# A change to a kernel

A Trainium2 kernel in Tile. Each change is traced through the code before it is run; then its result is given, and at the end why.

## The inputs

From the reference program:

~~~python
D_MODEL = 1024
BATCH = 1
SEQ = 512
DEPTH = 1
HEAD_DIM = 64
MIX_WIDTH = D_MODEL
N_HEADS_A = (MIX_WIDTH // 2) // HEAD_DIM
N_HEADS_B = (MIX_WIDTH // 2) // HEAD_DIM
D_NOPE = HEAD_DIM
D_ROPE = HEAD_DIM // 2
KV_RANK = 2 * HEAD_DIM
V_DIM = HEAD_DIM
IDX_HEADS = 8
IDX_DIM = HEAD_DIM
TOPK_MAX = 256
Q_BLOCK = 128
DILATED_PATTERNS = ((128, 1), (512, 4), (2048, 16))
CROSS_HEADS = 4
CROSS_HEAD_DIM = D_MODEL // CROSS_HEADS
MEM_TOKENS = 256
D_FF = 4 * D_MODEL
ROPE_THETA = 10000.0
NORM_EPS = 1e-6
IN_SIZES = (N_HEADS_A * D_NOPE,
            N_HEADS_A * D_ROPE,
            KV_RANK,
            D_ROPE,
            IDX_HEADS * IDX_DIM,
            IDX_DIM,
            IDX_HEADS,
            3 * N_HEADS_B * HEAD_DIM)
IN_COLS = 512 + 256 + 128 + 32 + 512 + 64 + 8 + 1536 if D_MODEL == 1024 else int(np.sum(IN_SIZES))
DEPTH_2 = 2
GRID_W = 64
CTX_LEN = 256
MIX_WIDTH_2 = D_MODEL
S5_WIDTH = (3 * MIX_WIDTH_2) // 4
S5_H = 16
S5_P = 64
CONV_K = 3
def setup_inputs(seed=0):
    out = dict(first_inputs(seed))
    for name, value in second_inputs(seed + 1).items():
        if name != "x":
            out[name + "_2"] = value
    return out
def setup_inputs(seed=0):
    import zlib
    import numpy as np
    out = dict(_drawn_inputs(seed))
    spreads = {}
    factors = {'norm_mix_g': 3.369,
     'kv_norm_g': 8.0,
     'norm_cross_g': 8.0,
     'norm_mem_g': 8.0,
     'norm_mlp_g': 3.66,
     'norm_final_g': 3.396,
     'ctx_2': 64.0,
     'c_ctx_2': 64.0,
     'norm_g_2': 8.0,
     'ada_b_2': 3.788,
     's5_lam_re_2': 64.0,
     's5_lam_im_2': 38.976,
     's5_log_step_2': 55.712,
     's5_b_re_2': 48.64,
     's5_b_im_2': 45.264,
     's5_c_re_2': 51.76,
     's5_c_im_2': 54.728,
     's5_d_2': 7.582,
     's5_glu_w_2': 2.945,
     's5_glu_b_2': 42.579,
     'pool_scale_2': 40.98,
     'final_g_2': 7.983}
    for name, (base, spread) in spreads.items():
        noise = np.random.default_rng([zlib.crc32(name.encode()), seed]).standard_normal(out[name].shape)
        drawn = base * np.exp(spread * noise) if base else spread * noise
        out[name] = __import__('jax').numpy.asarray(drawn.astype(out[name].dtype))
    for name, factor in factors.items():
        out[name] = (out[name] * factor).astype(out[name].dtype)
    return out
~~~

## The kernel

This version passes the check below. Parts that the changes do not touch are left out, as marked.

~~~python
import math
from itertools import chain
import numpy as np
import concourse.bass as bass
import concourse.tile as tile
from concourse import bacc, mybir
from concourse._compat import with_exitstack
from concourse.bass_utils import run_bass_kernel_spmd
from concourse.masks import make_identity
F32 = mybir.dt.float32
F32R = mybir.dt.float32r
AF = mybir.ActivationFunctionType
OP = mybir.AluOpType
AX = mybir.AxisListType
PSUM = bass.MemoryType.PSUM
S = 512
D = 1024
NB = S // 128
NEG = -1e30
TAKEN = -3e38
def shape_constants():
    f = np.float32
    c = {}
    def rope_tables(d):
        inv = np.power(f(10000.0), -np.arange(0, d, 2, dtype=f) / f(d)).astype(f)
        ang = (np.arange(S, dtype=f)[:, None] * inv[None, :]).astype(f)
        cos, sin = np.cos(ang), np.sin(ang)
        return np.concatenate([cos, cos], 1), np.concatenate([-sin, sin], 1)
# ... lines 29 to 36 left out
    mult += (rel >= 0) & (rel % 16 == 0)
    with np.errstate(divide="ignore"):
        dm = np.where(mult > 0, 8.0 * np.log(np.maximum(mult, 1)), NEG)
    cm = np.where(rel >= 0, 0.0, NEG)
    c["k_masks"] = np.ascontiguousarray(np.concatenate([dm, cm], 1).astype(f))
    rr, cc = np.divmod(np.arange(S), 64)
    omega = np.power(f(10000.0), -np.arange(256, dtype=f) / f(256)).astype(f)
    ra = (rr.astype(f)[:, None] * omega).astype(f)
    ca = (cc.astype(f)[:, None] * omega).astype(f)
    c["k_pos"] = np.concatenate([np.sin(ra), np.cos(ra), np.sin(ca), np.cos(ca)], 1).astype(f)
    t = np.arange(S).reshape(64, 8).T.ravel()
    w = 2 * np.pi * (np.outer(t, t) % S) / S
    c["k_dft"] = np.stack([np.cos(w), np.sin(w)]).astype(f)
    j = np.arange(64)
    w = 2 * np.pi * (np.outer(j, j) % 64) / 64
    norm = 1.0 / math.sqrt(S * 64)
    eye2 = np.eye(2)
    c["k_chan"] = np.concatenate([np.kron(eye2, np.cos(w)) * norm, -np.kron(eye2, np.sin(w)) * norm], 1).astype(f)
    pool = np.zeros((4, NB, 128, 144))
    for g, win in enumerate((2, 4, 8, 16)):
        m = np.zeros((S, S))
        for q in range(S):
            lo, hi = max(q - win // 2, 0), min(q + win // 2, S)
            m[lo:hi, q] = 1.0 / (hi - lo)
            m[q, q] -= 1.0
        wide = np.zeros((S, S + 16))
# ... lines 63 to 67 left out
class Net:
    def __init__(self, ctx, tc, A):
        self.ctx, self.tc, self.nc, self.A = ctx, tc, tc.nc, A
        self.n = 0
    def nm(self, s):
        self.n += 1
        return f"{s}_{self.n}"
    def setup(self):
        ctx, tc, nc, A = self.ctx, self.tc, self.nc, self.A
        P = lambda name, bufs, **k: ctx.enter_context(tc.tile_pool(name=name, bufs=bufs, **k))
        self.const = P("const", 1)
# ... lines 79 to 84 left out
        self.ident = self.const.tile([128, 128], F32, name="ident")
        make_identity(nc, self.ident)
        self.mhalf = self.const.tile([128, 1], F32, name="mhalf")
# ... lines 88 to 90 left out
    def t4k(self, name):
        return self.t4.tile([128, D], F32, tag="t4", name=self.nm(name))
    def b8(self, name, shape, dtype=F32, pool=None):
        return (pool or self.big).tile(list(shape), dtype, tag="b8", name=self.nm(name))
    def wload(self, src, nk, cols, pool=False, tile=None, parts=1):
        nc = self.nc
        if not isinstance(cols[0], tuple):
            cols = [cols]
        n = sum(b - a for a, b in cols)
        raw = self.wp.tile([128, nk, n], F32, tag="raw", name=self.nm("raw"))
        tile = tile or (lambda what, *a: self.wp.tile(*a, tag=what, name=self.nm(what)))
        hi = tile("whi", [128, nk, n], F32R)
        lo = tile("wlo", [128, nk, n], F32R)
        for j in range(parts):
            u = slice(j * nk // parts, (j + 1) * nk // parts)
            o = 0
            for a, b in cols:
                nc.sync.dma_start(raw[:, u, o:o + b - a],
                                  src[u.start * 128:u.stop * 128, a:b].rearrange("(k p) n -> p k n", p=128))
                o += b - a
            nc.scalar.activation(hi[:, u], raw[:, u], AF.Copy)
            for k in range(u.start, u.stop, 2) if pool else ():
                nc.gpsimd.tensor_sub(lo[:, k:k + 2], raw[:, k:k + 2], hi[:, k:k + 2].bitcast(F32))
            if not pool:
                nc.vector.tensor_sub(lo[:, u], raw[:, u], hi[:, u].bitcast(F32))
        return hi, lo
    def bank(self, tag, bufs):
        return self.ps.tile([128, 512], F32, tag=tag, bufs=bufs, name=self.nm(tag))
    def mm(self):
        return self.bank("mm", 3)
    def trp(self):
        return self.bank("tr", 2)
    def behind(self, n=200):
        return self.tc.high_priority(offset=-n)
    def step(self):
        for side in self.sides:
            next(side, None)
    def after(self, n, f):
        self.late.append((n, f))
    def flush(self, all=False):
        late, self.late = self.late, []
        for n, f in late:
            if n == 1 or all:
                f()
            else:
                self.late.append((n - 1, f))
    def mm3(self, out, ks):
        nc = self.nc
        n = len(ks)
        for i, ((lh, ll), (rh, rl)) in enumerate(ks):
            nc.tensor.matmul(out, lh, rh, start=(i == 0), stop=False)
            nc.tensor.matmul(out, lh, rl, start=False, stop=False)
            nc.tensor.matmul(out, ll, rh, start=False, stop=(i == n - 1))
    def gemm_tok(self, hT, W, cols, evac, blocks=range(NB), pool=99, last=1, then=None, ready=()):
        nk = len(hT)
        nums = list(range(len(cols)))
        groups = [[n] for n in nums[:len(cols) - last]] + [nums[len(cols) - last:]]
        for g in groups:
            ws = [ready[n] if n < len(ready) else self.wload(W, nk, cols[n], n >= pool) for n in g]
            self.step()
            for i in blocks:
                for n, w in zip(g, ws):
                    c = cols[n]
                    self.tok(hT, w, i, c[0] if not isinstance(c[0], tuple) else c[0][0], evac)
                if then and g is groups[-1]:
                    then(i)
        if then:
            self.flush(True)
    def tok(self, hT, w, i, c, evac):
        wh, wl = w
        n = wh.shape[2]
        p = self.mm()[:, :n]
        t = slice(i * 128, i * 128 + 128)
        self.mm3(p, [((h[:, t], l[:, t]), (wh[:, k], wl[:, k])) for k, (h, l) in enumerate(hT)])
        self.flush()
        evac(i, c, n, p)
    def gemm_ch(self, hT, W, cols, evac, pool=99, first=0, ready=()):
        nk = len(hT)
        nt = hT[0][0].shape[1]
        nums = list(range(len(cols)))
        groups = ([(nums[:first], 2)] if first else []) + [([n], 1) for n in nums[first:]]
        for g, parts in groups:
            ws = [ready[n] if n < len(ready) else self.wload(W, nk, cols[n], n >= pool) for n in g]
            self.step()
            for q in range(parts):
                t = slice(q * nt // parts, (q + 1) * nt // parts)
                for n, (wh, wl) in zip(g, ws):
                    for m in range(wh.shape[2] // 128):
                        p = self.mm()[:, :nt // parts]
                        u = slice(m * 128, m * 128 + 128)
                        self.mm3(p, [((wh[:, k, u], wl[:, k, u]), (h[:, t], l[:, t])) for k, (h, l) in enumerate(hT)])
                        self.flush()
                        evac(cols[n][0] + m * 128, t, p)
    def row(self, ap, dst, queue=None):
        (queue or self.nc.gpsimd).dma_start(dst, bass.AP(tensor=ap.tensor, offset=ap.offset, ap=[[0, 128], [1, dst.shape[1]]]))
        return dst
    def rms(self, x, n, junk, eps=1e-6):
        nc = self.nc
        ss = self.sm.tile([128, 1], F32, tag="ss", name=self.nm("ss"))
        nc.scalar.activation(junk, x, AF.Square, scale=1.0 / math.sqrt(n), accum_out=ss)
        r = self.sm.tile([128, 1], F32, tag="rinv", name=self.nm("rinv"))
        nc.gpsimd.tensor_scalar(r, ss, eps, 1.0, op0=OP.add, op1=OP.mult)
        nc.gpsimd.tensor_tensor(r, r, self.mhalf, op=OP.pow)
        return r
    def new_T(self, what, nk=8, nt=S, pool=None):
        per = 2048 // nt
        g = [(self.b8(what + "h", (128, per, nt), F32R, pool), self.b8(what + "l", (128, per, nt), F32R, pool))
             for _ in range(nk // per)]
        return g, [(h[:, k], l[:, k]) for h, l in g for k in range(per)]
    def to_T(self, h, parts, i, perm=False):
        nc = self.nc
        t = slice(i * 128, i * 128 + 128)
        per = parts[0][0].shape[1]
        nk = per * len(parts)
        for k0 in range(0, nk, 4):
            p = self.trp().rearrange("p (k t) -> p k t", t=128)
            for k in range(4):
                nc.tensor.transpose(p[:, k], h[:, (k0 + k) * 128:(k0 + k + 1) * 128], self.ident)
            hi, lo = parts[k0 // per]
            k = k0 % per
            if perm:
                f = lambda a: a[:, k:k + 4].rearrange("p a (k c) -> p a c k", k=8)[:, :, i * 16:i * 16 + 16]
                self.split(p.rearrange("p a (c k) -> p a c k", k=8), f(hi), f(lo))
            else:
                self.split(p, hi[:, k:k + 4, t], lo[:, k:k + 4, t])
    def split(self, src, hi, lo):
        self.nc.scalar.activation(hi, src, AF.Copy)
        self.nc.vector.tensor_sub(lo, src, hi.bitcast(F32))
    def norm_T(self, x, g, hT, i, shift=None, perm=False, wait=0):
        nc = self.nc
        h = self.t4k("h")
        r = self.rms(x, D, h)
        nc.vector.scalar_tensor_tensor(h, x, r, g, op0=OP.mult, op1=OP.mult)
        if shift is not None:
            (nc.gpsimd if i < NB - 1 else nc.vector).tensor_add(h, h, shift)
        self.after(wait + 1, lambda: self.to_T(h, hT, i, perm))
        if not wait:
            self.flush()
    def gain_row(self, ap):
        return self.row(ap, self.t4k("gain"))
    def rope(self, src, dst, cos, sin, nh, d):
        nc = self.nc
        hd = d // 2
        n = nh * d
        t = self.t4k("rope")
        a = t[:, :n].rearrange("p (h d) -> p h d", d=d)
        b = t[:, 512:512 + n].rearrange("p (h d) -> p h d", d=d)
        nc.vector.tensor_mul(a, src, cos[:, None, :].to_broadcast([128, nh, d]))
        nc.vector.tensor_mul(b[:, :, :hd], src[:, :, hd:], sin[:, None, :hd].to_broadcast([128, nh, hd]))
        nc.vector.tensor_mul(b[:, :, hd:], src[:, :, :hd], sin[:, None, hd:].to_broadcast([128, nh, hd]))
        nc.vector.tensor_add(dst, a, b)
    def load_x(self, i):
        t = self.t4k("x")
        self.nc.sync.dma_start(t, self.A["x"][0, i * 128:(i + 1) * 128, :])
        return t
    def tr(self, srcs, dst, vec=False):
        nc = self.nc
        p = self.trp().rearrange("p (k t) -> p k t", t=128)[:, :len(srcs)]
        m = srcs[0].shape[1]
        for k, s in enumerate(srcs):
            nc.tensor.transpose(p[:m, k], s, self.ident)
        if vec:
            nc.vector.tensor_copy(dst, p[:m])
        else:
            nc.scalar.activation(dst, p[:m], AF.Copy)
    def proj(self):
        nc, A = self.nc, self.A
        W = A["w_in"][0]
# ... lines 259 to 263 left out
        hp, hT = self.new_T("hT")
# ... lines 265 to 268 left out
        latent = [((768, 928), (1440, 1512))]
        ws = [self.wload(W, 8, latent[0], True, parts=2)]
# ... lines 271 to 288 left out
        self.wi = [None] + [self.sm.tile([128, 8], F32, name=f"wi{i}", bufs=1) for i in range(1, NB)]
        def sbuf(p, n):
            t = self.t4k("pe")
            nc.scalar.activation(t[:, :n], p, AF.Copy)
            return t[:, :n]
# ... lines 294 to 305 left out
            def late():
                pp = self.trp()
                nc.tensor.transpose(pp[:, :128], ckv, self.ident)
                nc.tensor.transpose(pp[:32, 128:256], kr, self.ident)
                nc.tensor.transpose(pp[:, 256:384], t[:, 256:384], self.ident)
                nc.scalar.activation(kc.rearrange("p (a t) -> p a t", a=2)[:, :, ts[i]],
                                     pp.rearrange("p (a t) -> p a t", a=2)[:, :, :128], AF.Copy)
                for k in self.kaT:
                    nc.vector.tensor_copy(k[64:96, :, ts[i]], pp[:32, None, 128:256].to_broadcast([32, 4, 128]))
            self.after(1, late)
        def e_idx(i, c, n, p):
            if i == 0:
                return
            p = sbuf(p, n)
            t = self.t4k("qi")[:, :n]
            self.rope(R3(p, 64), R3(t, 64), c64[i], s64[i], 4, 64)
            h = (c - 928) // 128
            self.after(1, lambda: self.tr([t[:, :128], t[:, 128:]], qiT[i][:, h:h + 2]))
        self.gemm_tok(hT, W, latent, e_lat, ready=ws)
        self.gemm_tok(hT, W, cols(928, 1440, 256), e_idx, blocks=range(1, NB))
# ... lines 326 to 336 left out
        def e_b(dst, base):
            def f(i, c, n, p):
                h0 = (c - base) // 64
                t = self.t4k("qkb")[:, :256]
                self.rope(R3(sbuf(p, n), 64), R3(t, 64), c64[i], s64[i], 4, 64)
                self.step()
                self.after(1, lambda: self.tr([t[:, :128], t[:, 128:]], dst[:, h0 // 2:h0 // 2 + 2, ts[i]], vec=bool(i % 2)))
            return f
        def e_v(i, c, n, p):
            c -= 2536
            nc.scalar.activation(self.vb[:, i, c:c + n], p, AF.Copy)
            self.step()
        self.sides = [chain(*[self.index(i, qiT[i], iq[i][:, 512:]) for i in range(1, NB)])]
        self.gemm_tok(hT, W, cols(2024, 2536, 256), e_b(self.kbT, 2024), pool=0)
        self.gemm_tok(hT, W, cols(1512, 2024, 256), e_b(self.qbT, 1512), pool=0)
        self.gemm_tok(hT, W, cols(2536, 3048, 256), e_v, pool=0)
# ... lines 353 to 355 left out
        for _ in self.sides[0]:
# ... lines 357 to 370 left out
            def late():
                pp = self.trp().rearrange("p (k t) -> p k t", t=128)
                for k in range(2):
                    nc.tensor.transpose(pp[:, k], t[:, k * 128:(k + 1) * 128], self.ident)
                for k in range(2):
                    for q in range(4):
                        dst, src = self.qaT[k][64:96, q, ts[i]], pp[q * 32:q * 32 + 32, k]
                        if q % 2:
                            nc.vector.tensor_copy(dst, src)
                        else:
                            nc.scalar.activation(dst, src, AF.Copy)
            self.after(1, late)
        def e_qn(c, t, p):
            q, h = self.qaT[c // 256], c // 64 % 4
            nc.scalar.activation(q[:64, h], p[:64], AF.Copy)
            nc.vector.tensor_copy(q[:64, h + 1], p[64:])
        self.gemm_tok(hT, W, [(512, 768)], e_qr, pool=0)
        self.gemm_ch(hT, W, cols(0, 512, 256), e_qn, pool=0)
# ... lines 389 to 391 left out
    def index(self, i, qiT, acc):
# ... lines 393 to 405 left out
        for j in range(16):
            m8 = self.sm.tile([128, 8], F32, tag="m8", name=self.nm("m8"))
# ... lines 408 to 413 left out
    def soft(self, p, mask, scale, w):
        nc = self.nc
        t = self.t4k("soft")
        s, e = t[:, :w], t[:, 512:512 + w]
        st = self.sm.tile([128, 4], F32, tag="st", name=self.nm("st"))
        nc.vector.tensor_tensor_reduce(s, p, mask, scale=-scale, scalar=3e38, op0=OP.add, op1=OP.min,
                                       accum_out=st[:, 0:1])
        nc.scalar.activation(e, s, AF.Exp, bias=st[:, 0:1], scale=-1.0, accum_out=st[:, 1:2])
        nc.vector.reciprocal(st[:, 2:3], st[:, 1:2])
        nc.vector.tensor_scalar(e, e, st[:, 2:3], None, op0=OP.mult)
        return e
    def attend(self, i, kind):
# ... lines 426 to 428 left out
        o = []
        def weights(hp):
            es = []
            for b in range(2):
# ... lines 433 to 442 left out
            return es
        def values(hp, es):
            pt = self.t4k("pt")
            for b, e in enumerate(es):
# ... lines 447 to 465 left out
        for hp in range(4):
# ... lines 467 to 469 left out
            self.after(1, lambda hp=hp, es=es: values(hp, es))
    def add_to_x(self, i, c, n, p):
        self.nc.vector.tensor_add(self.x[i][:, c:c + n], p, self.x[i][:, c:c + n])
    def mem_norm(self):
        nc, A = self.nc, self.A
        g = self.gain_row(A["norm_mem_g"][0])
        mp, self.mT = self.new_T("mT", nt=256)
        for i in range(2):
            x = self.t4k("mem")
            nc.sync.dma_start(x, A["mem"][0, i * 128:(i + 1) * 128, :])
            self.norm_T(x, g, mp, i)
    def mem_path(self):
        nc, A = self.nc, self.A
        self.kcT = self.b8("kcT", (128, 8, 256), pool=self.big2)
        self.vc = self.b8("vc", (128, 2, 1024), pool=self.big2)
        W = A["w_kv_cross"][0]
        self.gemm_ch(self.mT, W, cols(0, D, 256), lambda c, t, p: nc.scalar.activation(self.kcT[:, c // 128], p, AF.Copy))
        self.gemm_tok(self.mT, W, cols(D, 2 * D, 256),
                      lambda i, c, n, p: nc.scalar.activation(self.vc[:, i, c - D:c - D + n], p, AF.Copy),
                      blocks=range(2), pool=0)
    def cross(self):
        nc, A = self.nc, self.A
        g = self.gain_row(A["norm_cross_g"][0])
        hp, hT = self.new_T("hc")
        self.gemm_tok(self.oa[1], A["w_out"][0][:512], cols(0, D, 512), self.add_to_x, last=2,
                      then=lambda i: self.norm_T(self.x[i], g, hp, i, wait=2))
        self.mem_path()
        qT = [self.b8("qcT", (128, 4, 512)) for _ in range(2)]
        def e_q(c, t, p):
            k = c // 128
            nc.scalar.activation(qT[k // 4][:, k % 4], p, AF.Copy)
# ... lines 501 to 506 left out
        def weights(i, h):
            ts = slice(i * 128, i * 128 + 128)
            p = self.bank("sc", 2)[:, :256]
            for k in range(2):
                nc.tensor.matmul(p, qT[h // 2][:, 2 * (h % 2) + k, ts], self.kcT[:, 2 * h + k], start=(k == 0), stop=(k == 1))
            return self.soft(p, zero, 1.0 / 16, 256)
# ... lines 513 to 540 left out
        hp, self.hm = self.new_T("hm")
        self.gemm_tok(oT, A["w_o_cross"][0], cols(0, D, 256), self.add_to_x, last=2,
                      then=lambda i: self.norm_T(self.x[i], g, hp, i, wait=2))
    def mlp(self):
        nc, A = self.nc, self.A
        hT = self.hm
# ... lines 547 to 555 left out
            def e_up(c, t, p):
                k = c // 128 % 4
                w = t.stop - t.start
                b = self.t4k("r")
                r, s = b[:, :w], b[:, 512:512 + w]
                nc.scalar.activation(r, p, AF.Relu)
                nc.gpsimd.tensor_mul(s, r, r)
                nc.scalar.activation(ap[0][:, k, t], r, AF.Square)
                nc.vector.tensor_sub(ap[1][:, k, t], s, ap[0][:, k, t].bitcast(F32))
# ... lines 565 to 567 left out
        for _ in self.sides.pop():
            pass
        return aT
    def first(self):
        A = self.A
        self.proj()
        self.x = [self.load_x(i) for i in range(NB)]
        self.vectors()
        self.sides = [self.ada()]
        self.gemm_tok(self.ob[1], A["w_out"][0][512:], cols(0, D, 512), self.add_to_x)
        self.mem_norm()
        self.cross()
    def ada(self):
        nc, A = self.nc, self.A
# ... lines 582 to 584 left out
        cond = self.const.tile([128, 2, 8], F32, name="cond")
        ones = self.const.tile([128, 32], F32, name="ones")
# ... lines 587 to 590 left out
        self.adaD = self.dram.tile([2, 6144], F32, name="adaD")
# ... lines 592 to 627 left out
    def ada_rows(self, v, layer):
        o = layer * 3072
        return self.row(self.adaD[v, o + D:o + 2 * D], self.t4k("G")), self.row(self.adaD[v, o:o + D], self.t4k("shift"))
    def chunk_major(self, p, UC, m0, n):
        nc = self.nc
        for m in range(128 // n):
            dst = UC[:n, :, m0 + m]
            src = p[m * n:(m + 1) * n].rearrange("p (g h) -> p g h", h=16)
            if m % 2:
                nc.vector.tensor_copy(dst, src)
            else:
                nc.scalar.activation(dst, src, AF.Copy)
    def ctx_norm(self):
        nc, A = self.nc, self.A
        G, shift = self.ada_rows(1, 0)
        hp, self.cT = self.new_T("cx", nt=256)
        for i in range(2):
            x = self.t4k("ctx")
            nc.sync.dma_start(x, A["ctx_2"][0, i * 128:(i + 1) * 128, :])
            self.norm_T(x, G, hp, i, shift, perm=True)
    def s5_inputs(self, hT, w, u, ctx):
        nc = self.nc
        n, nb = (32, 2) if ctx else (64, NB)
        UC = self.b8("UC", (128, 16, 8, 16))
        for i in range(nb):
            self.tok(hT, w, i, 0, lambda i, c, _, p: self.chunk_major(p, UC, 8 // nb * i, n))
        ng = 512 // n
        for g0 in range(0, 16, ng):
            pt = self.trp().rearrange("p (g c) -> p g c", c=n)
            for g in range(ng):
                nc.tensor.transpose(pt[:, g], UC[:n, g0 + g].rearrange("p k h -> p (k h)"), self.ident[:n, :n])
            if ctx:
                nc.scalar.activation(u[:, :, 0:32], pt, AF.Copy)
                nc.vector.tensor_copy(u[:, :, 96:128], pt)
            elif g0:
                nc.vector.tensor_copy(u[:, g0:g0 + ng, 32:96], pt)
            else:
                nc.scalar.activation(u[:, g0:g0 + ng, 32:96], pt, AF.Copy)
    def exp(self, x, scr, minus1):
        nc = self.nc
        V = nc.vector
# ... lines 669 to 678 left out
        V.tensor_scalar(n, n, 127.0, 8388608.0, op0=OP.add, op1=OP.mult)
# ... lines 680 to 685 left out
    def s5_load(self):
        nc, A = self.nc, self.A
        self.bb = bb = self.pp.tile([128, 2, 784], F32, tag="bb", bufs=1, name="bb")
        self.cp = cp = self.pp.tile([128, 2, 768], F32, tag="cp", bufs=1, name="cp")
# ... lines 690 to 709 left out
        self.ds = ds = self.pp.tile([64, 24], F32, tag="ds", bufs=1, name="ds")
# ... lines 711 to 716 left out
    def s5_tables(self):
        nc, A = self.nc, self.A
        V = nc.vector
        N = 48
        lre, lim, st, x1, x2, x3, x4, nr, ni, sn, s2, e1, kr, ki, den, dr = [
            t[:N, k * 128:(k + 1) * 128] for t in [self.ptile("tab") for _ in range(4)] for k in range(4)]
        for ap, dst in ((A["s5_lam_re_2"], lre), (A["s5_lam_im_2"], lim)):
# ... lines 724 to 732 left out
        R = lambda t: t.rearrange("p (g q) -> p g q", g=2)
# ... lines 734 to 746 left out
        nc.scalar.activation(x2, th, AF.Sin, scale=0.5)
# ... lines 748 to 750 left out
        V.scalar_tensor_tensor(x3, x2, 1.0, e1, op0=OP.add, op1=OP.mult)
        V.tensor_add(nr, x3, x2)
        V.scalar_tensor_tensor(ni, e1, 1.0, sn, op0=OP.add, op1=OP.mult)
# ... lines 754 to 765 left out
        V.tensor_scalar(nr, nr, 1.0, None, op0=OP.add)
# ... lines 767 to 770 left out
        pw = self.pp.tile([128, 864], F32, tag="pw", bufs=1, name="pw")[:, :864].rearrange("p (r e n) -> p r e n", r=2, e=9)
        kap = self.pp.tile([128, 2, 48], F32, tag="kap", bufs=1, name="kap")
# ... lines 773 to 787 left out
        self.s5A = self.const.tile([128, 2, 2, 24], F32, name="s5A")
        self.s5B = self.const.tile([128, 2, 2, 24], F32, name="s5B")
# ... lines 790 to 806 left out
    def s5_matrices(self, pw, kap):
        nc, A = self.nc, self.A
        P = nc.gpsimd
        V = nc.vector
        self.WinD = self.dram.tile([128, 24, 2, 2, 128], F32, name="WinD")
        self.ED = self.dram.tile([128, 24, 2, 2, 128], F32, name="ED")
        self.WD = self.dram.tile([48, 16, 240], F32, name="WD")
        pp = self.ptile
        bb, cp = self.bb, self.cp
# ... lines 816 to 827 left out
        z0 = self.pp.tile([64, 24, 16], F32, tag="z0", bufs=1, name="z0")
        ds = self.ds
        for g in range(2):
            u = slice(32 * g, 32 * g + 32)
            V.tensor_mul(z0[u], self.ident[u, None, 32 * g:32 * g + 16].to_broadcast([32, 24, 16]),
                         ds[u, :, None].to_broadcast([32, 24, 16]))
        def cmul(e0, step, b, q, l0, n, minus):
            add, sub = (V.tensor_sub, V.tensor_add) if minus else (V.tensor_add, V.tensor_sub)
            lam, B, dst = [], [], []
# ... lines 837 to 888 left out
    def vectors(self):
        nc, A = self.nc, self.A
        t = self.t4k("vecs")[:32, :128]
        nc.gpsimd.dma_start(t[0:12], A["conv_w_2"][0].rearrange("k (a p) -> (k a) p", p=128))
        nc.gpsimd.dma_start(t[12:16], A["pool_scale_2"].rearrange("o (a p) -> (o a) p", p=128))
        nc.gpsimd.dma_start(t[16:22], A["s5_glu_b_2"].rearrange("o (a p) -> (o a) p", p=128))
        p = self.trp()
        nc.tensor.transpose(p[:, :22], t[:22], self.ident[:22, :22])
        v = self.const.tile([128, 22], F32, name="vecs")
        nc.vector.tensor_copy(v, p[:, :22])
        self.conv_w, self.pool_s, self.glu_b = v[:, 0:12], v[:, 12:16], v[:, 16:22]
    def prep(self):
        with self.tc.tile_pool(name="pp", bufs=7) as self.pp:
            yield from self.s5_load()
            tables = yield from self.s5_tables()
            yield
            yield
            yield from self.s5_matrices(*tables)
    def ptile(self, name):
        return self.pp.tile([128, 576], F32, tag="pp", name=self.nm(name))
    def nat(self, src, hi, lo):
        f = lambda a: a.rearrange("p (c k) -> p k c", k=8)
        return src.rearrange("p (k c) -> p k c", k=8), f(hi), f(lo)
    def gated(self, gate):
        nc = self.nc
        def f(i, c, n, p):
            t = self.t4k("gt")[:, :n]
            nc.vector.tensor_mul(t, p, gate[:, c:c + n])
            nc.vector.tensor_add(self.x[i][:, c:c + n], t, self.x[i][:, c:c + n])
        return f
    def even_in(self, aT, ws):
        nc, A = self.nc, self.A
        V = nc.vector
        W = A["even_w_in_2"][0]
        gf, G, shift = self.rows
        hp, hT = self.new_T("hl")
        def latent(i):
            x = self.x[i]
            r = self.rms(x, D, self.t4k("junk"))
            pos = self.t4k("pos")
            nc.sync.dma_start(pos, A["k_pos"][i * 128:(i + 1) * 128])
            V.scalar_tensor_tensor(x, x, r, gf, op0=OP.mult, op1=OP.mult)
            V.tensor_add(x, x, pos)
            self.norm_T(x, G, hp, i, shift, perm=True, wait=2 + 2)
        self.gemm_tok(aT, A["w_down"][0][7 * 512:], cols(0, D, 512), self.add_to_x, last=2, then=latent)
        U = [self.b8("U", (128, 16, 128)) for _ in range(3)]
        ws = ws + [self.wload(W, 8, (512, 768))]
        for ctx, h in ((True, self.cT), (False, hT)):
            for w, u in zip(ws, U):
                self.s5_inputs(h, w, u, ctx)
        return hT, U
    def even(self, hT, U, vpool):
        nc, A = self.nc, self.A
        V = nc.vector
        W = A["even_w_in_2"][0]
        St = vpool.tile([128, 96, 2, 2, 24], F32, name="St")
        fl = St.rearrange("p s d r g -> p (s d r g)")
        def steps(d, j0, dj, n, g0, gn, swap):
            a = ((95 - j0) * 96 + 48 if d else j0 * 96) + g0
            ap = [list(fl.ap[0]), [-96 * dj if d else 96 * dj, n], [-24 if swap else 24, 2], [1, gn]]
            return bass.AP(tensor=fl.tensor, offset=fl.offset + a + (24 if swap else 0), ap=ap)
        def tree(g0, gn):
            mt = [self.t4k("tree"), self.t4k("tree")]
# ... lines 952 to 967 left out
        for gp in range(24):
# ... lines 969 to 973 left out
            for d in range(2):
                for r in range(2):
                    for g in range(2):
                        nc.tensor.matmul(p[64 * g:64 * g + 64, 2 * d + r], win[:, gp % 2, d, r, 64 * g:64 * g + 64],
                                         U[o][:, 8 * g + l, 32 * d:32 * d + 96], start=True, stop=True)
            dst = St[:, :, :, :, gp].rearrange("p s d r -> p (d r) s")
            if gp % 2 and gp < 16:
                V.tensor_copy(dst, p)
            else:
                nc.scalar.activation(dst, p, AF.Copy)
        tree(0, 16)
        tree(16, 8)
        def at(j, swap=False):
            a0, a1 = j * 96, (95 - j) * 96 + 48
            ap = [list(fl.ap[0]), [a1 - a0, 2], [-24, 2] if swap else [24, 2], [1, 24]]
            return bass.AP(tensor=fl.tensor, offset=fl.offset + a0 + (24 if swap else 0), ap=ap)
        m1, m2 = self.t4k("scan")[:, :192].rearrange("p (m d r g) -> m p d r g", m=2, d=2, r=2)
        for j in range(32, 96):
            V.tensor_mul(m1, self.s5A, at(j - 1))
            V.tensor_mul(m2, self.s5B, at(j - 1, swap=True))
            V.tensor_add(m1, m1, at(j))
            V.tensor_add(at(j), m1, m2)
        sz = [self.b8("sz", (128, 4, 512)) for _ in range(2)]
        def e_z(c, ts, p):
            k = (c - D) // 128
            nc.scalar.activation(sz[k // 4][:, k % 4], p, AF.Silu)
        ub = [self.t4.tile([128, NB, 256], F32R, tag="t4", name=self.nm("ub")) for _ in range(2)]
        def pool_split(src, hi, lo):
            nc.scalar.activation(hi, src, AF.Copy)
            nc.gpsimd.tensor_sub(lo, src, hi.bitcast(F32))
        def e_ub(i, c, n, p):
            t = self.t4k("ubf")[:, :n]
            nc.scalar.activation(t, p, AF.Copy)
            pool_split(t, ub[0][:, i], ub[1][:, i])
        self.gemm_tok(hT, W, [(768, 1024)], e_ub, pool=0)
        zc = cols(D, 2 * D, 256)
        self.gemm_ch(hT, W, zc[3:], e_z, pool=0)
        yf = [self.t4.tile([128, 2, 512], F32R, tag="t4", name=self.nm("yf")) for _ in range(2)]
        fw = self.t4k("fw")
        fb, cc = fw[:, 0:256].rearrange("p (m n) -> p m n", m=2), fw[:, 256:512]
        nc.gpsimd.memset(fb, 0.0)
        nc.gpsimd.dma_start(cc, A["k_chan"])
        for g in range(4):
            q = slice(64 * (g % 2), 64 * (g % 2) + 64)
            nc.gpsimd.dma_start(fb[q, g // 2, q], A["fnet_w_2"][0, g])
        p = self.trp()
        for tr in range(2):
            for m in range(2):
                k = 2 * tr + m
                nc.tensor.matmul(p[:, k * 128:(k + 1) * 128], cc[:, tr * 128:(tr + 1) * 128], fb[:, m], start=True, stop=True)
        w12 = fw[:, 512:1024]
        nc.scalar.activation(w12, p, AF.Copy)
        pq = []
        for tr in range(2):
            wh, wl = self.wload(A["k_dft"][tr], 4, (0, 512), True)
            t = self.t4k("pq")
            for m in range(2):
                p = self.mm()
                u = slice(m * 128, m * 128 + 128)
                self.mm3(p, [((ub[0][:, i, u], ub[1][:, i, u]), (wh[:, i], wl[:, i])) for i in range(NB)])
                nc.scalar.activation(t[:, m * 512:m * 512 + 512], p, AF.Copy)
            pq.append(t)
        for m in range(2):
            p = self.mm()
            for tr in range(2):
                k = 2 * tr + m
                nc.tensor.matmul(p, w12[:, k * 128:(k + 1) * 128], pq[tr][:, m * 512:(m + 1) * 512],
                                 start=(tr == 0), stop=(tr == 1))
            t = self.t4k("fy")[:, :512]
            nc.scalar.activation(t, p, AF.Copy)
            nc.gpsimd.tensor_mul(t, t, sz[1][:, 2 + m])
            pool_split(*self.nat(t, yf[0][:, m], yf[1][:, m]))
        self.gemm_ch(hT, W, zc[:3], e_z, pool=0)
        YCs = []
        for o in range(3):
            T = self.b8("T", (128, 16, 128))
            for k in range(8):
                src = bass.AP(tensor=self.WD.tensor, offset=self.WD.offset + o * 16 * 3840 + (7 - k) * 16,
                              ap=[[240, 16], [3840, 16], [1, 128]])
                nc.sync.dma_start(T[k * 16:(k + 1) * 16], src)
            YCs.append(self.t4k("YC").rearrange("p (k l h) -> p k l h", k=8, h=16))
            for l0 in (0, 4):
                p = self.bank("sc", 2).rearrange("p (l n) -> p l n", l=4)
                for l in range(4):
                    for g in range(2):
                        k = 8 * g + l0 + l
                        nc.tensor.matmul(p[64 * g:64 * g + 64, l], U[o][:, k, 32:96], T[:, k], start=True, stop=True)
                nc.scalar.activation(YCs[o][:, :, l0:l0 + 4].rearrange("p k l h -> p l k h"),
                                     p.rearrange("p l (k h) -> p l k h", h=16), AF.Copy)
        gate = self.row(self.adaD[0, 2 * D:3 * D], self.t4k("gate"))
        def e_part(i, c, n, p):
            t = self.t4k("part")[:, :n]
            nc.scalar.activation(t, p, AF.Copy)
            nc.gpsimd.tensor_mul(t, t, gate[:, c:c + n])
            nc.gpsimd.tensor_add(self.x[i][:, c:c + n], t, self.x[i][:, c:c + n])
        self.gemm_tok([(yf[0][:, m], yf[1][:, m]) for m in range(2)], A["even_w_out_2"][0][768:], cols(0, D, 512), e_part, pool=0)
        ga = []
        for o in range(3):
            YC = YCs[o]
            for l0 in (0, 4):
                p = self.bank("sc", 2).rearrange("p (l n) -> p l n", l=4)
                for j in range(4):
                    l = l0 + j
                    gp = o * 8 + l
                    if j == 0:
                        E = self.b8("E", (128, 4, 2, 2, 128))
                        nc.sync.dma_start(E, self.ED[:, gp:gp + 4])
                    for d in range(2):
                        s0 = 1 if d else 31
# ... lines 1083 to 1090 left out
            ga.append(self.t4k("ga"))
            def late(g_o=ga[o], YC=YC):
                for k0 in (0, 4):
                    p = self.trp()
                    for k in range(4):
                        nc.tensor.transpose(p[:, k * 128:(k + 1) * 128], YC[:, k0 + k].rearrange("p l h -> p (l h)"), self.ident)
                    nc.scalar.activation(g_o.rearrange("p (g k c) -> p k g c", g=2, k=8)[:, k0:k0 + 4],
                                         p.rearrange("p (k g c) -> p k g c", k=4, g=2), AF.Gelu_apprx_tanh)
            self.after(1, late)
        self.flush()
        gT = []
        (gh, gl), = self.new_T("ga", nk=4)[0]
        gh2, gl2 = [self.t4.tile([128, 2, 512], F32R, tag="t4", name=self.nm("ga")) for _ in range(2)]
        for o, (hi, lo) in enumerate(((gh[:, 0:2], gl[:, 0:2]), (gh[:, 2:4], gl[:, 2:4]), (gh2, gl2))):
            self.split(ga[o].rearrange("p (g t) -> p g t", g=2), hi, lo)
            gT += [(hi[:, g], lo[:, g]) for g in range(2)]
        yp, yT = self.new_T("y", nk=8)
        def e_glu(c, ts, p):
            k = c // 128
            t = self.t4k("sg")[:, :512]
            nc.scalar.activation(t, p, AF.Sigmoid, bias=self.glu_b[:, k:k + 1])
            nc.gpsimd.tensor_mul(t, t, ga[k // 2][:, (k % 2) * 512:(k % 2) * 512 + 512])
            nc.gpsimd.tensor_mul(t, t, sz[k // 4][:, k % 4])
            hi, lo = yp[k // 4]
            self.split(*self.nat(t, hi[:, k % 4], lo[:, k % 4]))
        self.gemm_ch(gT, A["s5_glu_w_2"][0], cols(0, 768, 256), e_glu)
        return yT[:6], gate
    def odd(self, ye, gate, big3):
        nc, A = self.nc, self.A
        V = nc.vector
        W = A["odd_w_in_2"][0]
        ws = [self.wload(W, 8, (0, 256), tile=lambda *a: self.b8(*a, pool=big3))]
        G, shift = self.ada_rows(0, 1)
        hp, hT = self.new_T("h2")
        self.gemm_tok(ye, A["even_w_out_2"][0][:768], cols(0, D, 256), self.gated(gate), last=2,
                      then=lambda i: self.norm_T(self.x[i], G, hp, i, shift, wait=2))
        u = self.b8("pu", (128, NB, 512), pool=big3)
        def e_u(i, c, n, p):
            nc.scalar.activation(u[:, i, c:c + n], p, AF.Copy)
        self.gemm_tok(hT, W, cols(0, 512, 256), e_u, ready=ws)
        sz = [self.b8("sz", (128, 4, 512), pool=big3 if k else None) for k in range(2)]
        def e_z(c, ts, p):
            k = (c - 2048) // 128
            nc.scalar.activation(sz[k // 4][:, k % 4], p, AF.Silu)
# ... lines 1135 to 1151 left out
            def late(g=g, t=t):
                p = self.mm()
                nc.tensor.matmul(p, pw[:, g], t[:, :512], start=True, stop=True)
                V.scalar_tensor_tensor(t[:, 512:], p, self.pool_s[:, g:g + 1], sz[0][:, g], op0=OP.mult, op1=OP.mult)
                self.split(t[:, 512:], yp[0][0][:, g], yp[0][1][:, g])
# ... lines 1157 to 1159 left out
        def e_c(c, ts, p):
            nc.scalar.activation(cg[:, c // 128 - 4], p, AF.Copy)
        def e_x(c, ts, p):
            k = c // 128 - 8
            t = self.t4k("conv")
            o = cv[:, k]
            V.memset(t[:, 0:1], 0.0)
            V.memset(t[:, 513:514], 0.0)
            V.tensor_mul(t[:, 1:513], p, cg[:, k])
            w = lambda j: self.conv_w[:, 4 * j + k:4 * j + k + 1]
            nc.scalar.activation(o, t[:, 1:513], AF.Copy, scale=w(1))
            V.scalar_tensor_tensor(o, t[:, 0:512], w(0), o, op0=OP.mult, op1=OP.add)
            V.scalar_tensor_tensor(o, t[:, 2:514], w(2), o, op0=OP.mult, op1=OP.add)
            nc.gpsimd.tensor_mul(o, o, sz[1][:, k])
        def e_b(c, ts, p):
            k = c // 128 - 12
            t = self.t4k("yd")[:, :512]
            V.tensor_mul(t, p, cv[:, k])
            self.split(t, yp2[0][0][:, k], yp2[0][1][:, k])
# ... lines 1179 to 1181 left out
        gate = self.row(self.adaD[0, 3072 + 2 * D:3072 + 3 * D], self.t4k("gate"))
        g = self.gain_row(A["final_g_2"])
        self.gemm_tok(yT + yT2, A["odd_w_out_2"][0], cols(0, D, 256), self.gated(gate), last=2, then=lambda i: self.finish(i, g))
    def finish(self, i, g):
# ... lines 1186 to 1188 left out
        ss = self.sm.tile([128, 3], F32, tag="sf", bufs=4, name=self.nm("sf"))
# ... lines 1190 to 1197 left out
    def run(self):
        tc = self.tc
        self.setup()
        with tc.tile_pool(name="big2", bufs=4) as self.big2:
            self.first()
        aT = self.mlp()
        with tc.tile_pool(name="wx", bufs=2) as wx:
            held = lambda what, *a: wx.tile(*a, tag=what, name=self.nm(what))
            ws = [self.wload(self.A["even_w_in_2"][0], 8, c, True, held) for c in cols(0, 512, 256)]
            S = self.even_in(aT, ws)
        with tc.tile_pool(name="st", bufs=1) as vpool:
            ye = self.even(*S, vpool)
        with tc.tile_pool(name="big3", bufs=4) as big3:
            self.odd(*ye, big3)
def cols(a, b, n):
    return [(c, min(c + n, b)) for c in range(a, b, n)]
NAMES = ("x mem norm_mix_g w_in kv_norm_g w_uk w_uv w_out norm_cross_g norm_mem_g w_q_cross w_kv_cross w_o_cross "
# ... lines 1215 to 1217 left out
@with_exitstack
def tile_kernel(ctx, tc, A):
    Net(ctx, tc, A).run()
def kernel(**inputs):
    arrays = {n: np.asarray(inputs[n]) for n in NAMES}
    arrays.update(shape_constants())
    nc = bacc.Bacc("TRN2", target_bir_lowering=False, num_devices=1)
    A = {n: nc.dram_tensor(n + "_dram", list(a.shape), mybir.dt.from_np(a.dtype), kind="ExternalInput").ap()
         for n, a in arrays.items()}
    A["out"] = nc.dram_tensor("out_0_dram", [1, S, D], F32, kind="ExternalOutput").ap()
    with tile.TileContext(nc) as tc:
        tile_kernel(tc, A)
    r = run_bass_kernel_spmd(nc, [{n + "_dram": a for n, a in arrays.items()}], core_ids=[0])
    return r.results[0]["out_0_dram"]
~~~

## The check

Each version is built for the chip and then run in the instruction-level simulator with its race detector on. The run must end, and the outputs must be finite and agree with the reference within bounds. A version can fail by a data race, a semaphore race, a deadlock, NaN or inf, wrong values, a read of memory that it has not written, or a refusal by the build. The simulator fills memory that was never written with NaN and refuses most reads of bytes that still belong to an earlier tile. Tile gives a tile its slot at its first write; tiles of one tag take their slots in the order in which the code first writes them, while other ready work may be reordered; a deadlock over slots is found when the kernel is built.

## Change 1, to the kernel above

~~~diff
--- before.py
+++ after.py
@@ -45,8 +45,9 @@
     ca = (cc.astype(f)[:, None] * omega).astype(f)
     c["k_pos"] = np.concatenate([np.sin(ra), np.cos(ra), np.sin(ca), np.cos(ca)], 1).astype(f)
     t = np.arange(S).reshape(64, 8).T.ravel()
-    w = 2 * np.pi * (np.outer(t, t) % S) / S
-    c["k_dft"] = np.stack([np.cos(w), np.sin(w)]).astype(f)
+    w = 2 * np.pi * (np.outer(t, np.arange(S // 2).reshape(32, 8).T.ravel()) % S) / S
+    half = np.stack([np.cos(np.pi * t), 0 * t], 1)
+    c["k_dft"] = np.concatenate([np.cos(w), half, np.sin(w)], 1).astype(f)
     j = np.arange(64)
     w = 2 * np.pi * (np.outer(j, j) % 64) / 64
     norm = 1.0 / math.sqrt(S * 64)
@@ -108,11 +109,11 @@
                 nc.sync.dma_start(raw[:, u, o:o + b - a],
                                   src[u.start * 128:u.stop * 128, a:b].rearrange("(k p) n -> p k n", p=128))
                 o += b - a
-            nc.scalar.activation(hi[:, u], raw[:, u], AF.Copy)
-            for k in range(u.start, u.stop, 2) if pool else ():
-                nc.gpsimd.tensor_sub(lo[:, k:k + 2], raw[:, k:k + 2], hi[:, k:k + 2].bitcast(F32))
-            if not pool:
-                nc.vector.tensor_sub(lo[:, u], raw[:, u], hi[:, u].bitcast(F32))
+            pieces = lambda m: [slice(k, min(k + max(m // n, 1), u.stop)) for k in range(u.start, u.stop, max(m // n, 1))]
+            for k in pieces(1024):
+                nc.scalar.activation(hi[:, k], raw[:, k], AF.Copy)
+            for k in pieces(512 if pool else 1024):
+                (nc.gpsimd if pool else nc.vector).tensor_sub(lo[:, k], raw[:, k], hi[:, k].bitcast(F32))
         return hi, lo
     def bank(self, tag, bufs):
         return self.ps.tile([128, 512], F32, tag=tag, bufs=bufs, name=self.nm(tag))
@@ -141,7 +142,7 @@
             nc.tensor.matmul(out, lh, rh, start=(i == 0), stop=False)
             nc.tensor.matmul(out, lh, rl, start=False, stop=False)
             nc.tensor.matmul(out, ll, rh, start=False, stop=(i == n - 1))
-    def gemm_tok(self, hT, W, cols, evac, blocks=range(NB), pool=99, last=1, then=None, ready=()):
+    def gemm_tok(self, hT, W, cols, evac, blocks=range(NB), pool=99, last=1, then=None, ready=(), hold=False):
         nk = len(hT)
         nums = list(range(len(cols)))
         groups = [[n] for n in nums[:len(cols) - last]] + [nums[len(cols) - last:]]
@@ -154,7 +155,7 @@
                     self.tok(hT, w, i, c[0] if not isinstance(c[0], tuple) else c[0][0], evac)
                 if then and g is groups[-1]:
                     then(i)
-        if then:
+        if then and not hold:
             self.flush(True)
     def tok(self, hT, w, i, c, evac):
         wh, wl = w
@@ -216,13 +217,13 @@
     def split(self, src, hi, lo):
         self.nc.scalar.activation(hi, src, AF.Copy)
         self.nc.vector.tensor_sub(lo, src, hi.bitcast(F32))
-    def norm_T(self, x, g, hT, i, shift=None, perm=False, wait=0):
+    def norm_T(self, x, g, hT, i, shift=None, perm=False, wait=0, by=None):
         nc = self.nc
         h = self.t4k("h")
         r = self.rms(x, D, h)
         nc.vector.scalar_tensor_tensor(h, x, r, g, op0=OP.mult, op1=OP.mult)
         if shift is not None:
-            (nc.gpsimd if i < NB - 1 else nc.vector).tensor_add(h, h, shift)
+            (by or nc.vector).tensor_add(h, h, shift)
         self.after(wait + 1, lambda: self.to_T(h, hT, i, perm))
         if not wait:
             self.flush()
@@ -929,13 +930,14 @@
             nc.sync.dma_start(pos, A["k_pos"][i * 128:(i + 1) * 128])
             V.scalar_tensor_tensor(x, x, r, gf, op0=OP.mult, op1=OP.mult)
             V.tensor_add(x, x, pos)
-            self.norm_T(x, G, hp, i, shift, perm=True, wait=2 + 2)
-        self.gemm_tok(aT, A["w_down"][0][7 * 512:], cols(0, D, 512), self.add_to_x, last=2, then=latent)
+            self.norm_T(x, G, hp, i, shift, perm=True, wait=5, by=nc.gpsimd if i in (0,1,2,) else V)
+        self.gemm_tok(aT, A["w_down"][0][7 * 512:], cols(0, D, 512), self.add_to_x, last=2, then=latent, hold=True)
         U = [self.b8("U", (128, 16, 128)) for _ in range(3)]
         ws = ws + [self.wload(W, 8, (512, 768))]
         for ctx, h in ((True, self.cT), (False, hT)):
             for w, u in zip(ws, U):
                 self.s5_inputs(h, w, u, ctx)
+            self.flush(True)
         return hT, U
     def even(self, hT, U, vpool):
         nc, A = self.nc, self.A
@@ -987,7 +989,7 @@
             a0, a1 = j * 96, (95 - j) * 96 + 48
             ap = [list(fl.ap[0]), [a1 - a0, 2], [-24, 2] if swap else [24, 2], [1, 24]]
             return bass.AP(tensor=fl.tensor, offset=fl.offset + a0 + (24 if swap else 0), ap=ap)
-        m1, m2 = self.t4k("scan")[:, :192].rearrange("p (m d r g) -> m p d r g", m=2, d=2, r=2)
+        m1, m2 = self.const.tile([128, 192], F32, name="scan").rearrange("p (m d r g) -> m p d r g", m=2, d=2, r=2)
         for j in range(32, 96):
             V.tensor_mul(m1, self.s5A, at(j - 1))
             V.tensor_mul(m2, self.s5B, at(j - 1, swap=True))
@@ -1005,9 +1007,17 @@
             t = self.t4k("ubf")[:, :n]
             nc.scalar.activation(t, p, AF.Copy)
             pool_split(t, ub[0][:, i], ub[1][:, i])
-        self.gemm_tok(hT, W, [(768, 1024)], e_ub, pool=0)
+        self.gemm_tok(hT, W, [(768, 1024)], e_ub)
         zc = cols(D, 2 * D, 256)
-        self.gemm_ch(hT, W, zc[3:], e_z, pool=0)
+        self.gemm_ch(hT, W, zc[3:] + zc[:3], e_z, pool=0)
+        Ts = []
+        for o in range(3):
+            T = self.b8("T", (128, 16, 128))
+            for k in range(8):
+                src = bass.AP(tensor=self.WD.tensor, offset=self.WD.offset + o * 16 * 3840 + (7 - k) * 16,
+                              ap=[[240, 16], [3840, 16], [1, 128]])
+                nc.sync.dma_start(T[k * 16:(k + 1) * 16], src)
+            Ts.append(T)
         yf = [self.t4.tile([128, 2, 512], F32R, tag="t4", name=self.nm("yf")) for _ in range(2)]
         fw = self.t4k("fw")
         fb, cc = fw[:, 0:256].rearrange("p (m n) -> p m n", m=2), fw[:, 256:512]
@@ -1023,34 +1033,37 @@
                 nc.tensor.matmul(p[:, k * 128:(k + 1) * 128], cc[:, tr * 128:(tr + 1) * 128], fb[:, m], start=True, stop=True)
         w12 = fw[:, 512:1024]
         nc.scalar.activation(w12, p, AF.Copy)
+        minus = fw[:, 256:512]
+        nc.scalar.activation(minus, p[:, 256:], AF.Copy, scale=-1.0)
         pq = []
-        for tr in range(2):
-            wh, wl = self.wload(A["k_dft"][tr], 4, (0, 512), True)
-            t = self.t4k("pq")
+        for a, b in ((0, 258), (258, 514)):
+            wh, wl = self.wload(A["k_dft"], 4, (a, b), True)
+            t = self.t4k("pq")[:, :2 * (b - a)].rearrange("p (m n) -> p m n", m=2)
             for m in range(2):
-                p = self.mm()
+                p = self.mm()[:, :b - a]
                 u = slice(m * 128, m * 128 + 128)
                 self.mm3(p, [((ub[0][:, i, u], ub[1][:, i, u]), (wh[:, i], wl[:, i])) for i in range(NB)])
-                nc.scalar.activation(t[:, m * 512:m * 512 + 512], p, AF.Copy)
+                nc.scalar.activation(t[:, m], p, AF.Copy)
             pq.append(t)
         for m in range(2):
-            p = self.mm()
-            for tr in range(2):
-                k = 2 * tr + m
-                nc.tensor.matmul(p, w12[:, k * 128:(k + 1) * 128], pq[tr][:, m * 512:(m + 1) * 512],
-                                 start=(tr == 0), stop=(tr == 1))
+            u = slice(m * 128, m * 128 + 128)
             t = self.t4k("fy")[:, :512]
-            nc.scalar.activation(t, p, AF.Copy)
+            tk = t.rearrange("p (k c) -> p k c", k=8)
+            cp = lambda dst, src: nc.scalar.activation(dst, src, AF.Copy)
+            p = self.mm()[:, :258]
+            nc.tensor.matmul(p, w12[:, u], pq[0][:, m], start=True, stop=False)
+            nc.tensor.matmul(p[:, :256], w12[:, 256:][:, u], pq[1][:, m], start=False, stop=True)
+            cp(tk[:, :, 0:32], p[:, :256].rearrange("p (k c) -> p k c", k=8))
+            cp(t[:, 32:33], p[:, 256:257])
+            p = self.mm()[:, :256]
+            nc.tensor.matmul(p, w12[:, u], pq[0][:, m, :256], start=True, stop=False)
+            nc.tensor.matmul(p, minus[:, u], pq[1][:, m], start=False, stop=True)
+            cp(tk[:, 1:, 32:][:, ::-1, ::-1], p[:, 32:].rearrange("p (k c) -> p k c", k=7))
+            cp(t[:, 33:64][:, ::-1], p[:, 1:32])
             nc.gpsimd.tensor_mul(t, t, sz[1][:, 2 + m])
             pool_split(*self.nat(t, yf[0][:, m], yf[1][:, m]))
-        self.gemm_ch(hT, W, zc[:3], e_z, pool=0)
         YCs = []
-        for o in range(3):
-            T = self.b8("T", (128, 16, 128))
-            for k in range(8):
-                src = bass.AP(tensor=self.WD.tensor, offset=self.WD.offset + o * 16 * 3840 + (7 - k) * 16,
-                              ap=[[240, 16], [3840, 16], [1, 128]])
-                nc.sync.dma_start(T[k * 16:(k + 1) * 16], src)
+        for o, T in enumerate(Ts):
             YCs.append(self.t4k("YC").rearrange("p (k l h) -> p k l h", k=8, h=16))
             for l0 in (0, 4):
                 p = self.bank("sc", 2).rearrange("p (l n) -> p l n", l=4)
@@ -1061,12 +1074,7 @@
                 nc.scalar.activation(YCs[o][:, :, l0:l0 + 4].rearrange("p k l h -> p l k h"),
                                      p.rearrange("p l (k h) -> p l k h", h=16), AF.Copy)
         gate = self.row(self.adaD[0, 2 * D:3 * D], self.t4k("gate"))
-        def e_part(i, c, n, p):
-            t = self.t4k("part")[:, :n]
-            nc.scalar.activation(t, p, AF.Copy)
-            nc.gpsimd.tensor_mul(t, t, gate[:, c:c + n])
-            nc.gpsimd.tensor_add(self.x[i][:, c:c + n], t, self.x[i][:, c:c + n])
-        self.gemm_tok([(yf[0][:, m], yf[1][:, m]) for m in range(2)], A["even_w_out_2"][0][768:], cols(0, D, 512), e_part, pool=0)
+        self.gemm_tok([(yf[0][:, m], yf[1][:, m]) for m in range(2)], A["even_w_out_2"][0][768:], cols(0, D, 512), self.gated(gate), pool=0)
         ga = []
         for o in range(3):
             YC = YCs[o]
@@ -1104,13 +1112,15 @@
         for o, (hi, lo) in enumerate(((gh[:, 0:2], gl[:, 0:2]), (gh[:, 2:4], gl[:, 2:4]), (gh2, gl2))):
             self.split(ga[o].rearrange("p (g t) -> p g t", g=2), hi, lo)
             gT += [(hi[:, g], lo[:, g]) for g in range(2)]
+            for k in (2 * o, 2 * o + 1):
+                z = sz[k // 4][:, k % 4]
+                nc.gpsimd.tensor_mul(z, z, ga[o][:, (k % 2) * 512:(k % 2) * 512 + 512])
         yp, yT = self.new_T("y", nk=8)
         def e_glu(c, ts, p):
             k = c // 128
             t = self.t4k("sg")[:, :512]
             nc.scalar.activation(t, p, AF.Sigmoid, bias=self.glu_b[:, k:k + 1])
-            nc.gpsimd.tensor_mul(t, t, ga[k // 2][:, (k % 2) * 512:(k % 2) * 512 + 512])
-            nc.gpsimd.tensor_mul(t, t, sz[k // 4][:, k % 4])
+            V.tensor_mul(t, t, sz[k // 4][:, k % 4])
             hi, lo = yp[k // 4]
             self.split(*self.nat(t, hi[:, k % 4], lo[:, k % 4]))
         self.gemm_ch(gT, A["s5_glu_w_2"][0], cols(0, 768, 256), e_glu)
~~~

### Trace

1. The hunks in order.
   - `k_dft` becomes one [512, 514] array: 256 cosine columns, a two-column `half`, and 256 sine columns.
   - `wload` cuts its hi and lo work into `pieces`.
   - `gemm_tok` gains `hold`.
   - `norm_T` gains `by`; the shift default becomes `nc.vector`.
   - `even_in` uses `wait=5` and `hold=True`, with `flush(True)` inside the ctx loop.
   - The scan scratch moves from tag `t4` to `const`.
   - `e_ub` weights use the vector engine.
   - The `zc` gemms are merged, and the three `T` loads (tag `b8`) move up and are kept in `Ts`.
   - `minus` is put in `fw[:, 256:512]`, and the DFT is folded in half.
   - `e_part` becomes `self.gated(gate)`.
   - `sz` is pre-multiplied by `ga`, and `e_glu` uses one vector multiply.

2. `wload` pieces. For n=256, nk=8, parts=1 and pool, hi pieces are 1024//256=4 (0:4, 4:8) and lo pieces are 2 (0:2 to 6:8). For the 232-column latent load with parts=2, u=0:4 gives hi 0:4 and lo 0:2, 2:4; u=4:8 gives the same shifted by 4. For n=258, nk=4, hi is 0:3, 3:4 and lo is four single slices, because max(512//258,1)=1. For n=512 the steps are 2 and 1. `min(..., u.stop)` ends the last slice, so every k is written once in both tiles.

3. Held transposes: could hT be read before it is written? `after(wait + 1, ...)` stores 6, and an entry runs on its sixth `flush()`. There are two columns per block, since `last=2`. Block 0's entry sees two flushes in each of blocks 1, 2 and 3, so it runs in the last tok. Blocks 1, 2 and 3 have had 4, 2 and 0 flushes by the end. The ctx pass runs 3 weights x 2 blocks = 6 toks: block 1 runs at its second, block 2 at its fourth, block 3 at its sixth. `self.flush(True)` follows the ctx pass and precedes the pass that reads hT, so all columns are emitted before that read.

4. Slots under that delay. Block 0's `to_T` is emitted before `latent(3)` makes its tiles, so h1, h2, h3 are the live h tiles then. With the old count of 5, block 1 had four flushes by then, so the same three were live. The ctx pass makes no `t4` tile. For `b8`, block 0's `to_T` covers k0=0 and k0=4, so all four `hl` tiles are first written before `UC` and `U`, as before. The PSUM `tr` bank of a late call is written and evacuated inside the call, between a tok's matmuls and its evac, so it does not straddle the `pt` of `s5_inputs`. No slot cycle appears.

5. `norm_T` engine. `by` is gpsimd for i 0 to 2 and V for 3, the old choice there; ctx and odd now use vector. All operands are SBUF fp32, legal on both engines.

6. The scan tile. [128, 192] fp32 is 768 bytes per partition, and 2x2x2x24=192 matches the rearrange. Its first access is `V.tensor_mul(m1, ...)`, a write; m2 is also written before the add. The total SBUF cannot be formed because `setup` is partly left out; the growth is small.

7. `zc` order and `b8`. `zc[3:]` gives k=6,7 in `sz[1]`; `zc[:3]` gives k=0 to 5. All of `sz[0]` is written before its readers. In the earlier order `sz[0]` was also first written with hT and U live, so that demand is unchanged. Does the `T` trio lock up? hT's last reader is now the gemm emitted before the `T` loads, so hT's four slots come free without anything later; three serve T. The T DMAs on `nc.sync` need hT's slots, which come free only after the gemm has used its weights, so the queue does not hold them behind T. Each T is released after its YC matmuls, before the `E` tiles are needed. `WD` is filled by the side generator drained at `for _ in self.sides.pop()` in `mlp`, well before this.

8. `minus` overwrites `cc`. The four matmuls reading `cc` are emitted before it, and the activation itself reads their result `p`, so the write depends on those matmuls. Columns 512:1024 hold `w12`, disjoint from 256:512. `p[:, 256:]` is the tr=1 half, [m0 | m1], so `minus[:, u]` is the negative of `w12[:, 256:][:, u]`.

9. DFT table. Token position k*64+c is t=8c+k. Column k*32+c of the cosine or sine part is frequency 8c+k with c<32, so 0 to 255. Column 256 is cos(pi t), frequency 256, and column 257 is zero padding. The slices (0,258) and (258,514) are 258 and 256 wide. `pq` views use 516 and 512 of 1024 floats. A 258-column fp32 output takes 1032 bytes of a 2 KiB bank.

10. Accumulation on unequal widths: does the second matmul spoil columns 256 and 257? The first has `start=True` over 258 columns; the second adds on 256 with `start=False`. The Trainium skill's PSUM page states that a matmul without the first flag adds where the written bit is set; columns outside it stay. Sine at frequency 256 is zero, so column 256 is already complete.

11. Mirror placement, by hand. The first evac puts column k*32+c at position k*64+c, c<32: 256 elements; column 256 goes to position 32, which is k=0, c=32, frequency 256. In the second bank, column (k,c), k>=1, belongs to 512-8c-k = 8(63-c)+(8-k). `tk[:, 1:, 32:]` reversed twice sends index (a,b) to (7-a, 63-b); a=k-1 gives 8-k. For k=1, c=0 that is k'=7, c'=63, frequency 511: correct. For k=7, c=31 it is k'=1, c'=32, frequency 257: correct. For k=0, column c goes to 64-c: `t[:, 33:64]` reversed sends j=0 (c=1) to 63, frequency 504, and j=30 (c=31) to 33, frequency 264. The count is 256+1+224+31=512, with no hole or overlap before the gpsimd multiply. The negated sine term has the right sign. Negative strides already appear in `at`; whether slicing accepts `::-1` is not shown by a printed line.

12. Gate changes. `gated` multiplies PSUM by `gate` on vector, with only one PSUM input, then adds to x: the same arithmetic as `e_part`, with one `t4` temporary. For `sz`, o covers k=2o and 2o+1 with the same `ga` halves `e_glu` used; each `sz` slice is multiplied once, after `ga` is filled by the flushed late calls, and before `e_glu`. Rows 2 and 3 of `sz[1]` are not touched. Both operands share the k-major order, so the product is unchanged.

13. Weighing. Hold and flush order, folded frequencies, tile reuse and operand legality all close. The riskiest new access is the reversed write into `fy`, closed by the index map `tk[:, 1:, 32:][:, ::-1, ::-1]`. What remains is the builder's view of reversed slices and 768 bytes more of `const`. The forecast is a pass.

Verdict before the run: it passes the check (chance of passing: 87 in 100).

### Result

The version passed the check.

## Why change 1 passed

A near version read memory that it had not written, or went out of bounds:

~~~text
RuntimeError: Attempt to read data for sbuf tensor hlh_1461_8466 (id: 972) accessed memory that's potentially conflicting with
  - al_1388_7983 (line 94, id: 920)
~~~

From that version to this one (the hunks that bear on the fault; 6 others are left out):

~~~diff
--- before.py
+++ after.py
@@ -930,13 +931,12 @@
             V.scalar_tensor_tensor(x, x, r, gf, op0=OP.mult, op1=OP.mult)
             V.tensor_add(x, x, pos)
-            self.norm_T(x, G, hp, i, shift, perm=True, wait=5)
+            self.norm_T(x, G, hp, i, shift, perm=True, wait=5, by=nc.gpsimd if i in (0,1,2,) else V)
         self.gemm_tok(aT, A["w_down"][0][7 * 512:], cols(0, D, 512), self.add_to_x, last=2, then=latent, hold=True)
         U = [self.b8("U", (128, 16, 128)) for _ in range(3)]
         ws = ws + [self.wload(W, 8, (512, 768))]
-        for part in (slice(0, 2), slice(2, 3)):
-            for ctx, h in ((True, self.cT), (False, hT)):
-                for w, u in zip(ws[part], U[part]):
-                    self.s5_inputs(h, w, u, ctx)
-        self.flush(True)
+        for ctx, h in ((True, self.cT), (False, hT)):
+            for w, u in zip(ws, U):
+                self.s5_inputs(h, w, u, ctx)
+            self.flush(True)
         return hT, U
     def even(self, hT, U, vpool):
~~~

The easiest break is the held transposes in `even_in`. With `wait=5` and `hold=True`, block 3's `to_T` needs six flushes and has had none when `gemm_tok` returns. Because `perm=True`, block i writes columns k*64+16i to k*64+16i+15 for every k, so even `tok(hT, w, 0)` reads block 3's columns 48 to 63 and 112 to 127.

Here `for w, u in zip(ws, U)` runs three weights over two ctx blocks: six toks, six flushes, and the sixth emits block 3's `to_T` in the last ctx tok. `self.flush(True)` inside the ctx loop empties the list before the `hT` pass in any case.

The near version splits the loop with `for part in (slice(0, 2), slice(2, 3))` and flushes everything only after both parts. Its first ctx pass gives four flushes, so block 3 still lacks two when the hT toks start. `tok` calls `mm3` before `flush`, so toks 0 and 1 read columns of `hlh` that nothing has written. The message names `hlh` against `al`, likely a lo tile of `aT` that held the slot earlier; the exact read is not named. The deciding rule, that such bytes still belong to the earlier tile, comes from the check and the message; the order comes from the code.

On a chip. No chip run of this version is shown, and a pass in the simulator leaves that open.

The trace in hindsight. The forecast was right. Step 3 decided it: its count of six ctx toks and the flush ahead of the hT pass is the protection that the near version lacks. It did not say that `perm=True` makes every hT tok read all four blocks' columns, but its claim that all are emitted first covers that.

Recounted: 2, 4 and 6 ctx flushes for blocks 1, 2 and 3, and 256+1+224+31=512.

Step 7's filling of `WD` by the generator drained in `mlp` rests on left-out lines. The result settles step 11's doubt over `::-1` slices and step 6's over space.

To carry over. When delayed writes are counted in flushes and a loop between them and their reader is reordered, recount the flushes before the first read, and check through any permutation which blocks that read covers.
